# A change to a kernel

A Trainium2 kernel in raw Bass. Each change is traced through the code before it is run; then its result is given, and at the end why.

## The inputs

From the reference program:

~~~python
D_MODEL = 1024
BATCH = 1
SEQ = 512
DEPTH = 1
HEAD_DIM = 64
N_HEADS_A = 8
N_KV_A = 2
N_HEADS_B = 8
N_KV_B = 2
WIDTH_A = N_HEADS_A * HEAD_DIM
WIDTH_B = N_HEADS_B * HEAD_DIM
MIX_WIDTH = WIDTH_A + WIDTH_B
Q_BLOCK = 128
WINDOW = 128
GRID_W = 64
ROPE_THETA = 10000.0
EPS = 1e-6
D_FF = ((8 * D_MODEL + 3 * 256 - 1) // (3 * 256)) * 256
IN_COLS = (N_HEADS_A + 2 * N_KV_A + N_HEADS_B + 2 * N_KV_B) * HEAD_DIM
SPLITS = tuple(int(s) for s in np.cumsum([WIDTH_A, N_KV_A * HEAD_DIM, N_KV_A * HEAD_DIM,
                                           WIDTH_B, N_KV_B * HEAD_DIM])[:])
PLE_DIM = 256
D_POOL = D_MODEL // 2
POOL_WINDOWS = (2, 4, 8, 16)
N_POOL_GROUPS = len(POOL_WINDOWS)
POOL_GROUP_DIM = D_POOL // N_POOL_GROUPS
SB_HEADS = 8
SB_HEAD_DIM = 64
D_SB = SB_HEADS * SB_HEAD_DIM
D_FF_2 = ((8 * D_MODEL // 3 + 255) // 256) * 256
D_IN = D_POOL + 3 * D_SB + 2 * D_MODEL
RMS_EPS = 1e-6
_drawn_inputs = setup_inputs
def setup_inputs(seed=0):
    out = dict(first_inputs(seed))
    for name, value in second_inputs(seed + 1).items():
        if name != "x":
            out[name + "_2"] = value
    return out
def setup_inputs(seed=0):
    import zlib
    import numpy as np
    out = dict(_drawn_inputs(seed))
    spreads = {}
    factors = {'sink_b': 8.0,
     'norm_mix_2': 7.882,
     'pool_scale_2': 8.0,
     'norm_ffn_2': 19.236,
     'norm_ple_2': 64.0,
     'norm_final_2': 7.431,
     'p_2': 3.765,
     'w_ple_gate_2': 5.641,
     'w_ple_proj_2': 3.772}
    for name, (base, spread) in spreads.items():
        noise = np.random.default_rng([zlib.crc32(name.encode()), seed]).standard_normal(out[name].shape)
        drawn = base * np.exp(spread * noise) if base else spread * noise
        out[name] = __import__('jax').numpy.asarray(drawn.astype(out[name].dtype))
    for name, factor in factors.items():
        out[name] = (out[name] * factor).astype(out[name].dtype)
    return out
~~~

## The kernel

This version passes the check below. Parts that the changes do not touch are left out, as marked.

~~~python
D = 1024
S = 512
P = 128
KD = D // P
FF = 2816
KF = FF // P
HD = 64
NH = 8
NB = S // P
EPS = 1e-6
SCALE = HD ** -0.5
POOL_WINDOWS = (2, 4, 8, 16)
# ... lines 13 to 43 left out
G_QN = sum(GAIN_W)
G_KN = G_QN + 1
G_QROT, G_KROT = G_QN + 2, G_QN + 3
G_SINK = G_QN + 4
G_COLS = G_SINK + NH
# ... lines 49 to 51 left out
C_HONE, C_MASK = C1_AT, C1_AT + 2 * P
C_COSA, C_SINA, C_COSB, C_SINB = (C1_AT + 4 * P + S * i for i in range(4))
C_COLS = C_SINB + S
SINK_AT = 3 * P
# ... lines 56 to 67 left out
STEPS = [(0, 2 * c + n, b, 0, NB) for c in range(NH // 2) for b in range(NB) for n in range(2)] + [
    (1, 2 * c + n, b, max(b - 1, 0), min(b + 2, NB)) for c in range(NH // 2) for b in range(NB) for n in range(2)]
def build(nc, xT, x, pT, weights, gains, consts, out):
    import concourse.bass as bass
    from concourse import mybir
    from contextlib import ExitStack
# ... lines 74 to 77 left out
    ctx = ExitStack()
    with ctx:
        def sb(name, shape, dt=f32, stack=ctx):
            return stack.enter_context(nc.sbuf_tensor(name, shape, dt))
        def sem(name):
            return ctx.enter_context(nc.semaphore(name))
        sb("first_row", [P, 224])
        X = sb("X", [P, KD, S])
        with ExitStack() as landing:
            w_raw = [sb(f"w_raw{i}", [P, RAW], stack=landing) for i in range(SLOTS)]
        w_lo = [sb(f"w_lo{i}", [P, RAW], f32r) for i in range(SLOTS)]
        with ExitStack() as attention:
            sb("w_hi_first", [P, 2, RAW], stack=attention)
            PT3 = sb("PT3", [P, NB, S], stack=attention)
        w_hi = [sb(f"w_hi{i}", [P, RAW], f32r) for i in range(SLOTS)]
        with ExitStack() as late_projection:
            sb("PP_front", [P, 4, S], stack=late_projection)
            wl = sb("wl", [P, 4, 2, 2 * P], f32r, late_projection)
        PP = sb("PP", [P, KD, S])
        with ExitStack() as first_block:
            p_hi = sb("p_hi", [P, 2, S], f32r, first_block)
            p_lo = sb("p_lo", [P, 2, S], f32r, first_block)
        OB = sb("OB", [P, 4, S])
        ident = sb("ident", [P, P])
        ones = sb("ones", [P, P])
        gain = sb("gain", [P, G_COLS])
        stat = sb("stat", [P, 5, NB])
        sb("row_end", [P, 16])
        with ExitStack() as mixer:
            wq_raw = sb("wq_raw", [P, 4 * P], stack=mixer)
# ... lines 108 to 115 stand in the diff
        factors_sb = sb("factors_sb", [P, S])
        with ExitStack() as lowpart:
            h_lo = sb("h_lo", [P, KD, S], f32r, lowpart)
        F = sb("F", [P, KD, S])
        with ExitStack() as highpart:
            OT = sb("OT", [P, 8, S], stack=highpart)
        h_hi = sb("h_hi", [P, KD, S], f32r)
        with ExitStack() as st:
            with ExitStack() as st2:
                F1 = sb("F1", [P, KD, S], stack=st2)
                wp_raw = sb("wp_raw", [P, RAW], stack=st2)
                wp_hi = sb("wp_hi", [P, RAW], f32r, st2)
                wp_lo = sb("wp_lo", [P, RAW], f32r, st2)
            QA = sb("QA", [P, NH // 2, S], stack=st)
            QB = sb("QB", [P, NH // 2, S], stack=st)
            KA = sb("KA", [P, 2, S], stack=st)
            KB = sb("KB", [P, 2, S], stack=st)
            prob = sb("prob", [P, 3, S], stack=st)
            VA = sb("VA", [P, NB, P], stack=st)
            VB = sb("VB", [P, NB, P], stack=st)
            with ExitStack() as st2:
                c1 = sb("c1", [P, C_COLS - C1_AT], stack=st2)
            sb("c1_head", [P, C_COSA - C1_AT], stack=st)
            sb("c1_tables", [P, 4 * S], stack=st)
            PT = sb("PT", [P, 2, NB, S], stack=st)
            ysq = sb("ysq", [P, 2, S], stack=st)
            rt = sb("rt", [P, 5, S], stack=st)
            ident_r = sb("ident_r", [P, P], f32r, st)
            mask_r = sb("mask_r", [P, 2, P], f32r, st)
            nmax = sb("nmax", [P, 64], stack=st)
            den = sb("den", [P, 64], stack=st)
            rden = sb("rden", [P, 64], stack=st)
        with ExitStack() as st:
            mid_hi = sb("mid_hi", [P, KF, S], f32r, st)
            mid_lo = sb("mid_lo", [P, KF, S], f32r, st)
        with ExitStack() as st:
            with ExitStack() as st2:
                Q2 = sb("Q2", [P, 4, S], stack=st2)
                K2 = sb("K2", [P, 4, S], stack=st2)
                V2 = sb("V2", [P, NB, S], stack=st2)
                with ExitStack() as st3:
                    E2 = sb("E2", [P, 2, 1280], stack=st3)
                with ExitStack() as st3:
                    A2 = sb("A2", [P, 2, 1280], stack=st3)
                E2_lo = sb("E2_lo", [P, 2, 1280], f32r, st2)
                E2_hi = sb("E2_hi", [P, 2, 1280], f32r, st2)
            with ExitStack() as st2:
                pl_hi = sb("pl_hi", [P, 4, S], f32r, st2)
                pl_lo = sb("pl_lo", [P, 4, S], f32r, st2)
            with ExitStack() as st2:
                m_hi = sb("m_hi", [P, KD, S], f32r, st2)
                m_lo = sb("m_lo", [P, KD, S], f32r, st2)
            sb("mixer_room", [P, 3 * 4 * S + 4 * 1280], stack=st)
            GA = sb("GA", [P, KD, S], stack=st)
            GB = sb("GB", [P, KD, S], stack=st)
# ... lines 171 to 176 stand in the diff
        ps = ctx.enter_context(nc.psum_tensor("ps", [P, 8, S], f32))
        R_BANK, SS_BANK, STEP_BANK = 4, 5, 6
        HSUM_BANK, SIDE_BANK = 6, 7
        raw_landed = [sem(f"raw_landed{i}") for i in range(SLOTS)]
        wp_landed, wp_hi_ready, wp_lo_ready, wl_lo_ready = (
            sem(n) for n in ("wp_landed", "wp_hi_ready", "wp_lo_ready", "wl_lo_ready"))
        gate_ready = sem("gate_ready")
        zeroed = sem("zeroed")
        hi_ready, lo_ready = sem("hi_ready"), sem("lo_ready")
        first_landed = [sem(f"first_landed{q}") for q in range(4)]
        first_hi, first_lo = sem("first_hi"), sem("first_lo")
        wq_landed, wq_hi_ready, wq_lo_ready = (sem(n) for n in ("wq_landed", "wq_hi_ready", "wq_lo_ready"))
        pool_done, pool_out = sem("pool_done"), sem("pool_out")
        group_done = sem("group_done")
        evac_act, evac_dve = sem("evac_act"), sem("evac_dve")
        x_landed = [sem(f"x_landed{i}") for i in range(5)]
        rows_landed = [sem(f"rows_landed{b}") for b in range(NB)]
        gain_landed, c0_landed, c1_landed, c2_landed, p_landed = (
            sem(n) for n in ("gain_landed", "c0_landed", "c1_landed", "c2_landed", "p_landed"))
        p_hi_ready, p_lo_ready = sem("p_hi_ready"), sem("p_lo_ready")
        dve_self, act_self = sem("dve_self"), sem("act_self")
        ysq_ready, hsum_done, hvar_ready, hguess_ready, hroot_ready, hwide_ready, hspread, v_ready = (
            sem(n) for n in ("ysq_ready", "hsum_done", "hvar_ready", "hguess_ready",
                             "hroot_ready", "hwide_ready", "hspread", "v_ready"))
        vtr_done, roped, keys_ready = sem("vtr_done"), sem("roped"), sem("keys_ready")
# ... lines 202 to 210 stand in the diff
        sink_ready = sem("sink_ready")
        sig_ready, merged, m_hi_ready, m_lo_ready = (sem(n) for n in ("sig_ready", "merged", "m_hi_ready", "m_lo_ready"))
        x_new = [sem(f"x_new{i}") for i in range(3)]
        silu_ready, prod_ready, prod_hi, prod_lo = (
            sem(n) for n in ("silu_ready", "prod_ready", "prod_hi_ready", "prod_lo_ready"))
        half_done, half_in, half_added = sem("half_done"), sem("half_in"), sem("half_added")
        x_scaled, last_scaled, turned = sem("x_scaled"), sem("last_scaled"), sem("turned")
        out_ready, out_act, out_stored = sem("out_ready"), sem("out_act"), sem("out_stored")
        class Count:
            def __init__(self, sem, base=0):
                self.sem, self.base = sem, base
            def __call__(self, n):
                return self.sem, self.base + n
# ... lines 224 to 235 left out
        class Norm:
            def __init__(self, n, kind, before):
# ... lines 238 to 242 left out
                tiles = [sq[:, 0, :], sq[:, 1, :], hf[:, 0, :], hf[:, 1, :]]
# ... lines 244 to 297 left out
        PT_slots = [PT[:, 0, :, :], PT[:, 1, :, :], w_raw[2][:, :].rearrange("p (k s) -> p k s", k=NB), PT3[:, :, :]]
        x_rows = PT[:, :, :, :].rearrange("p i b s -> p (i b s)")
        y_last = [sq[:, 1, :], hf[:, 0, :], hf[:, 1, :], sq[:, 0, :]]
# ... lines 301 to 309 left out
        def tr_bank(s):
            return 4 + (s + 1) % 2
        def out_bank(c):
            return 6 if c < 7 else 5
        def roped_upto(j):
            return sum(c not in V1 for c in ORDER1[:j + 1])
        HALF = S // 2
        def half_of(i):
            return slice(i * HALF, (i + 1) * HALF)
        GATE_BANKS, SUM_BANKS = (3, 6), (5, 7)
        TURNED_BANKS = ((0, 3), (1, 5), (4, 6), (2, 7))
        TURNED = [(0, 0), (1, 0), (2, 0), (3, 0), (0, 1), (1, 1), (2, 1), (3, 1)]
        def gcol(name, k):
# ... lines 323 to 328 stand in the diff
            return raw_landed[u % SLOTS], 16 * (u // SLOTS + (u % SLOTS > 0))
        def quarter(t, q):
            return t[:, q * RAW // 4:(q + 1) * RAW // 4]
        def tiles_of(u):
            if U_DOWN1 <= u < U_IN2 or U_DOWN2 <= u < U_PLEG:
                return DOWN_TILES
            return 16
        @block.sync
        def _(sp):
            def load(u):
                slot, width = u % SLOTS, tiles_of(u) * P
                if u >= SLOTS:
                    sp.wait_ge(group_done, USED[u - SLOTS])
                if u == U_OUT1 + 2:
                    sp.wait_ge(av_done, NH)
# ... lines 344 to 353 left out
            for b in range(NB):
# ... lines 355 to 359 left out
            for u in range(U_OUT1 + SLOTS, N_UNITS):
                load(u)
                if u == U_IN2 + SLOTS - 1:
                    sp.dma_start(E2[:, 0, 0:3 * P], consts[:, C_TRI:C_TRI + 3 * P]).then_inc(c2_landed, 16)
# ... lines 364 to 372 left out
            sp.wait_ge(out_stored, 16 * 2 * NB)
        @block.gpsimd
        def _(pool):
            def sum_squares(nm):
                if nm.kind == "split":
                    pool.wait_ge(*nm.before.total(1))
                    pool.wait_ge(*nm.squares(1))
                    for j in range(1, nm.pooled):
                        pool.wait_ge(*nm.squares(j + 1))
                        if j > 1:
                            pool.wait_ge(*nm.summed(j - 1))
                        nc.gpsimd.tensor_tensor(sqsum[:, :], nm.squared[0] if j == 1 else sqsum[:, :], nm.squared[j],
                                                ALU.add).then_inc(nm.summed.sem, 1)
                    return
                if nm.before is not None:
                    pool.wait_ge(*nm.before.total(1))
                nc.gpsimd.memset(sqsum[:, :], 0.0).then_inc(nm.summed.sem, 1)
                for j in range(nm.sums - 1):
                    pool.wait_ge(*nm.squares(j + 1))
# ... lines 392 to 408 stand in the diff
        def _(pe):
            def mm(out, lhsT, rhs, start=True, stop=True, loose=False):
                return nc.tensor.matmul(out, lhsT, rhs, start=start, stop=stop, skip_group_check=loose)
            def three(bank, slot, t, hi, lo, start, stop):
                whi = (wp_hi if slot is None else w_hi[slot])[:, t * P:(t + 1) * P]
                wlo = (wp_lo if slot is None else w_lo[slot])[:, t * P:(t + 1) * P]
                mm(ps[:, bank, :], whi, hi, start, False)
                mm(ps[:, bank, :], whi, lo, False, False)
                return mm(ps[:, bank, :], wlo, hi, False, stop)
            def wait_bank(phase, j):
                if BEFORE[phase, j]:
                    e, n = BEFORE[phase, j]
                    pe.wait_ge(evac_act if e == "A" else evac_dve, n)
            def group(slot, t0, ks, bank, hi, lo, start=True, stop=True, ready=None, hooks={}):
                for n, k in enumerate(ks):
                    if n in hooks:
                        hooks[n]()
                    if ready is not None:
                        pe.wait_ge(ready[0], ready[1] + k + 1)
# ... lines 428 to 430 left out
            def first_units(phase, u, units, ks, hi, lo, readies, before={}, per=2):
                for n, (k, ready) in enumerate(zip(ks, readies)):
                    if n in before:
                        before[n]()
                    pe.wait_ge(*ready)
# ... lines 436 to 456 left out
            def total(nm):
                for src, ready, n in ((sqsum[:, :], nm.summed, nm.n), (sq[:, (nm.n - 1) % 2, :], nm.squares, nm.n)):
                    pe.wait_ge(*ready(n))
                    for b in range(NB):
                        last = mm(ps[:, nm.ss_bank, b * P:(b + 1) * P], src[:, b * P:(b + 1) * P], ones[:, :],
                                  ready is nm.summed and b == 0, True, loose=True)
                last.then_inc(nm.total.sem, 1)
            def sum_part(nm, j):
# ... lines 465 to 468 left out
                src = sqsum[:, :] if j < nm.pooled else nm.squared[j]
                for b in range(NB):
                    last = mm(ps[:, nm.ss_bank, b * P:(b + 1) * P], src[:, b * P:(b + 1) * P], ones[:, :],
                              j < nm.pooled and b == 0, True, loose=True)
# ... lines 473 to 476 left out
            def wide_total(nm):
                pe.wait_ge(*nm.summed(nm.sums))
                mm(ps[:, nm.ss_bank, :], ones[:, :], sqsum[:, :]).then_inc(nm.total.sem, 1)
            def spread(out, b):
                return nc.tensor.transpose(out, stat[:, 3, b:b + 1].to_broadcast([P, P]), ident[:, :])
            def spread_heads(n):
# ... lines 483 to 489 left out
                for b in range(NB):
# ... lines 491 to 493 left out
            def factor(nm):
                pe.wait_ge(*nm.root(1))
                if nm.before is not None:
                    pe.wait_ge(*nm.before.factor_used)
                for b in range(NB):
# ... lines 499 to 501 left out
            def item(j):
                c = ORDER1[j]
                if c in V1:
# ... lines 505 to 507 left out
                    for b in range(NB):
# ... lines 509 to 512 left out
                if c in NORMED:
# ... lines 514 to 519 left out
                    at = C_HONE - C1_AT
                    for b in range(NB):
                        o = 8 * n + 2 * b
                        last = mm(ps[:, HSUM_BANK, o:o + 2], ysq[:, n % 2, b * P:(b + 1) * P], c1[:, at:at + P:HD],
                                  n == 0 and b == 0, True, loose=True)
                    last.then_inc(hsum_done, 1)
            def scores(t):
# ... lines 527 to 544 left out
                at = SINK_AT - w if kind else 0
                if kind:
                    pe.wait_ge(sink_ready, 2 * (t - 16) + 2)
                if kind:
                    for n in range(2):
                        bank = ps[:, (2 * t + n) % 4, at:at + w].rearrange("p (j c) -> p j c", c=P)
                        if k1 - k0 == 3:
                            mm(bank[:, 0:3:2, :], ident_r[:, :], mask_r[:, :, :], True, False, loose=True)
                        elif b:
                            mm(bank[:, 0, :], ident_r[:, :], mask_r[:, 0, :], True, False, loose=True)
                        else:
                            mm(bank[:, 1, :], ident_r[:, :], mask_r[:, 1, :], True, False, loose=True)
                for n in range(2):
                    r = slice(HD * n, HD * n + HD)
                    last = mm(ps[:, (2 * t + n) % 4, at:at + w], q[r, c, b * P:(b + 1) * P],
                              k[r, (c // 2 + n) % 2, k0 * P:k1 * P], kind == 0, True, loose=True)
# ... lines 561 to 563 left out
            for _ in range(WARM):
                mm(ps[:, SIDE_BANK, 0:P], zeros, zeros)
# ... lines 566 to 593 left out
            def weighted(c, n):
                if n == 0:
                    if c == NH - 1:
# ... lines 597 to 602 left out
                order = ([(kb, 0, NB) for kb in range(NB)] if 2 * c < NH else
                         [(1, 0, 3), (0, 0, 2), (2, 1, 4), (3, 2, 4)])
                kb, q0, q1 = order[n]
                for g in (2 * c, 2 * c + 1):
                    r, v, kv = HD * (g % 2), (VA if g < NH else VB), (g % NH) // 4
                    part = mm(ps[r:r + HD, out_bank(c), q0 * P:q1 * P], v[:, kb, kv * HD:(kv + 1) * HD],
                              PT_slots[g % 4][:, kb, q0 * P:q1 * P], n == 0, n == len(order) - 1, loose=True)
# ... lines 610 to 612 left out
            for s, (kind, h, b, k0, k1) in enumerate(STEPS):
# ... lines 614 to 628 left out
                for kb in range(k0, k1):
                    last = nc.tensor.transpose(ps[:, tr_bank(s), (kb - k0) * P:(kb - k0 + 1) * P],
                                               prob[:, s % 3, (kb - k0) * P:(kb - k0 + 1) * P], ident[:, :])
# ... lines 632 to 656 left out
            def ple_late(j):
                pe.wait_ge(wl_lo_ready, 1)
                wait_bank("plel", j)
                for k in range(2):
                    whi, wlo = (wl[:, j, part, k * P:(k + 1) * P] for part in range(2))
                    bank = ps[:, BANK["plel", j], :]
                    mm(bank, whi, p_hi[:, k, :], k == 0, False)
                    mm(bank, whi, p_lo[:, k, :], False, False)
                    last = mm(bank, wlo, p_hi[:, k, :], False, k == 1)
# ... lines 666 to 692 left out
            def vee(i):
# ... lines 694 to 696 left out
                for b in range(NB):
# ... lines 698 to 704 left out
            def pool_map(i, bank):
                pe.wait_ge(wq_lo_ready, 1)
                pe.wait_ge(pl_lo_ready, i + 1)
                wt = slice(i * P, (i + 1) * P)
                mm(ps[:, bank, :], wq_hi[:, wt], pl_hi[:, i, :], True, False)
                mm(ps[:, bank, :], wq_hi[:, wt], pl_lo[:, i, :], False, False)
                mm(ps[:, bank, :], wq_lo[:, wt], pl_hi[:, i, :], False, True).then_inc(pool_done, 1)
            ZAT = [0, 512, 1024, 896]
            Z2 = [ps[:, 3 * n:3 * n + 3, :].rearrange("p b s -> p (b s)") for n in range(2)]
            def both_scores(i):
                if i:
                    pe.wait_ge(a_done, 2 * i)
# ... lines 717 to 727 stand in the diff
                    pe.wait_ge(evac_dve, EVAC["in2", j - 2][1])
                elif j % 4 == 1:
                    pe.wait_ge(ob_ready, (j - 16) // 4)
                else:
                    pe.wait_ge(evac_dve, EVAC["in2", j - (2 if j % 4 == 2 else 1)][1])
                if j % 2 == 0:
                    pe.wait_ge(lo_ready, U_IN2 + j // 2)
                group((U_IN2 + j // 2) % SLOTS, j % 2 * KD, KS, BANK["in2", j], h_hi, h_lo)
            def cumulate(h):
                Z = Z2[h % 2]
# ... lines 738 to 750 stand in the diff
                pe.wait_ge(a_done, 2 * i + 2)
                pe.wait_ge(pool_out, i + 1)
                for kb in range(NB):
                    for n in range(2):
                        w, r, h = S - kb * P, slice(HD * n, HD * n + HD), 2 * i + n
                        last = mm(ps[r, 7, kb * P:S], V2[:, kb, h * HD:(h + 1) * HD],
                                  A2[:, n, ZAT[kb]:ZAT[kb] + w], kb == 0, kb == 3, loose=True)
                last.then_inc(av2_done, 1)
            pe.wait_ge(c2_ready, 2)
            for i in range(NH // 2):
                both_scores(i)
                gate_chunk(16 + 4 * i)
# ... lines 763 to 784 left out
            sqsum_all = sqsum[:, :]
            def final_part(i, src):
                for b in (2 * i, 2 * i + 1):
                    last = mm(ps[:, SUM_BANKS[i], b * P:(b + 1) * P], src[:, b * P:(b + 1) * P], ones[:, :],
                              src is sqsum_all and b == 2 * i, True, loose=True)
# ... lines 790 to 799 left out
            for i in range(2):
                bank = ps[:, GATE_BANKS[i], half_of(i)]
                for k in KS:
                    t = slice((KD + k) * P, (KD + k + 1) * P)
                    mm(bank, w_hi[slot][:, t], h_hi[:, k, half_of(i)], k == 0, False)
                    mm(bank, w_hi[slot][:, t], h_lo[:, k, half_of(i)], False, False)
                    last = mm(bank, w_lo[slot][:, t], h_hi[:, k, half_of(i)], False, k == KD - 1)
# ... lines 807 to 810 left out
            square = sq[:, 1, :]
# ... lines 812 to 815 left out
            final_part(0, sq[:, 0, :])
            final_part(1, sq[:, 0, :])
# ... lines 818 to 835 left out
        def _(act):
# ... lines 837 to 841 left out
            def af(out, in_, func, **kw):
                return nc.scalar.activation(out, in_, func, **kw)
            def split(u):
                slot, width = u % SLOTS, tiles_of(u)
                act.wait_ge(*landed(u))
                af(w_hi[slot][:, 0:width * P], w_raw[slot][:, 0:width * P], ACT.Copy).then_inc(hi_ready, 1)
# ... lines 848 to 857 left out
            def high_one(nm, dst, k, n0):
                act.wait_ge(*nm.f32(k + 1))
                af(dst[:, n0 + k, :], hf[:, k % 2, :], ACT.Copy).then_inc(nm.hi.sem, 1)
# ... lines 861 to 863 left out
            def late_part(nm, name, k):
                af(h_hi[:, k, :], X[:, k, :], ACT.Copy, scale=gcol(name, k)).then_inc(nm.hi.sem, 1)
# ... lines 866 to 875 left out
            for k in range(KD):
                if k < 2 or k % 2 == 0:
                    act.wait_ge(x_landed[k if k < 2 else k // 2 + 1], 16)
                af(h_hi[:, k, :], X[:, k, :], ACT.Copy, scale=gcol("norm_mix_pre", k)).then_inc(n_mix_pre.hi.sem, 1)
                if k % 2 == 0:
                    act.wait_ge(first_landed[k // 2], 16)
                    af(quarter(w_hi[0], k // 2), quarter(w_raw[0], k // 2), ACT.Copy).then_inc(first_hi, 1)
            split(1)
            def vee_block(j, b):
                c = ORDER1[j]
                v = af((VA if c == 5 else VB)[:, b, :], ps[:, vee_bank(j), b * P:(b + 1) * P], ACT.Copy,
                       scale=stat[:, 3, b:b + 1])
                if b == NB - 1:
                    v.then_inc(v_ready, 1)
            def finish(j):
                c = ORDER1[j]
                if c in V1:
                    act.wait_ge(vtr_done, V1.index(c) + 1)
                    act.wait_ge(*n_mix_pre.root(1))
                    for b in range(NB):
# ... lines 896 to 901 left out
            def widen(j):
# ... lines 903 to 906 left out
                af(rt[:, 2 + n % 2, :].rearrange("p (c h) -> p c h", h=HD),
                   head_stat(3, n).unsqueeze(2).to_broadcast([P, 2 * NB, HD]), ACT.Copy).then_inc(hwide_ready, 1)
            def swap_keys(j):
                c = ORDER1[j]
                if c in (4, 10):
                    k = KA if c == 4 else KB
                    act.wait_ge(roped, ROPED.index(c) + 1)
                    for i in range(2):
                        last = af(k[HD * (1 - i):HD * (2 - i), 1, :], k[HD * i:HD * i + HD, 0, :], ACT.Copy)
                    last.then_inc(keys_ready, 1)
            def row_squares(b):
# ... lines 918 to 920 left out
                if b == NB - 1:
                    row.then_inc(n_mix_pre.total.sem, 1)
            def evacuate(j):
# ... lines 924 to 932 left out
                af(y_of(j), ps[:, BANK["in1", j], :], ACT.Copy).then_inc(evac_act, 1)
            for j in range(LATE1):
# ... lines 935 to 941 left out
                if j == 2:
                    for b in range(NB):
# ... lines 944 to 952 left out
                if j == 5:
                    act.wait_ge(p_landed, 16)
                    af(p_hi[:, :, :], hf[:, :, :], ACT.Copy).then_inc(p_hi_ready, 1)
                if j == 6:
                    act.wait_ge(c0_landed, 32)
                    act.wait_ge(c1_landed, 16)
                    af(ident_r[:, :], ident[:, :], ACT.Copy).then_inc(masks_ready, 1)
                    af(mask_r[:, :, :], c1[:, C_MASK - C1_AT:C_MASK - C1_AT + 2 * P].rearrange("p (m c) -> p m c", m=2),
                       ACT.Copy).then_inc(masks_ready, 1)
            widen(LATE1 - 2)
            def copy_pt(s):
# ... lines 964 to 969 left out
                af(PT_slots[(2 * c + s % 2) % 4][:, k0:k1, b * P:(b + 1) * P],
                   ps[:, tr_bank(s), 0:n * P].rearrange("p (b c) -> p b c", b=n), ACT.Copy).then_inc(pt_ready, 1)
            def copy_out(c):
                act.wait_ge(av_done, c + 1)
                af(OT[:, c, :], ps[:, out_bank(c), :], ACT.Copy).then_inc(ot_ready, 1)
# ... lines 975 to 977 left out
            def exponential(s):
# ... lines 979 to 983 left out
                at = SINK_AT + 1 - w if kind else 0
                af(prob[:, s % 3, 0:w], ps[:, s % 4, at:at + w], ACT.Exp, bias=nmax[:, s:s + 1],
                   accum_out=den[:, s:s + 1]).then_inc(exp_done, 1)
            for s in range(len(STEPS)):
# ... lines 988 to 1007 left out
                if LATE_V <= s < LATE_V + NB:
# ... lines 1009 to 1028 left out
            af(wp_hi[:, 0:RAW // 2], wp_raw[:, 0:RAW // 2], ACT.Copy).then_inc(wp_hi_ready, 1)
            af(wl[:, :, 0, :], wp_raw[:, RAW // 2:RAW].rearrange("p (c x) -> p c x", c=4), ACT.Copy
               ).then_inc(wp_hi_ready, 1)
            for j in range(KD):
                act.wait_ge(group_done, GROUP["out1", j])
                square(n_mix_post, j, ps[:, j % 4, :])
                af(F1[:, j, :], ps[:, j % 4, :], ACT.Copy).then_inc(evac_act, 1)
# ... lines 1036 to 1038 left out
            def ple_out(phase, j):
                act.wait_ge(group_done, GROUP[phase, j])
                af(PP[:, j + 4 * (phase == "plel"), :], ps[:, BANK[phase, j], :], ACT.Copy).then_inc(evac_act, 1)
# ... lines 1042 to 1051 left out
            def ffn(phase, u_ff, mids0, nm, wide):
                for i in range(KF // 2):
                    if i or not wide:
                        split(u_ff + 2 * i + 2)
                    for c in range(2):
                        act.wait_ge(evac_dve, EVAC[phase, 4 * i + c][1])
                        af(sq[:, c, :], sq[:, c, :], ACT.Silu).then_inc(silu_ready, 1)
                    for c in range(2):
                        act.wait_ge(prod_ready, mids0 + 2 * i + 1 + c)
                        af(mid_hi[:, 2 * i + c, :], hf[:, c, :], ACT.Copy).then_inc(prod_hi, 1)
# ... lines 1062 to 1070 left out
            def down1(j):
                square(n_ffn_post, j, ps[:, j % 2, :])
                af(F[:, j, :], ps[:, j % 2, :], ACT.Copy).then_inc(evac_act, 1)
# ... lines 1074 to 1087 left out
            def finish_vee(i):
                act.wait_ge(v2tr_done, i + 1)
                af(V2[:, :, i * P:(i + 1) * P], ps[:, 4 + i % 2, :].rearrange("p (b c) -> p b c", b=NB),
                   ACT.Copy).then_inc(v2_ready, 1)
            for u in range(2, 8):
                split(U_IN2 + u + 2)
                if u == 3:
                    act.wait_ge(wq_landed, 16)
                    af(wq_hi[:, :], wq_raw[:, :], ACT.Copy).then_inc(wq_hi_ready, 1)
                if u == 2:
                    act.wait_ge(c2_landed, 32)
                    af(c2[:, 0:3 * P], E2[:, 0, 0:3 * P], ACT.Copy).then_inc(c2_ready, 1)
                    af(c2[:, 3 * P:4 * P], ident[:, :], ACT.Copy).then_inc(c2_ready, 1)
# ... lines 1101 to 1103 left out
            Z2 = [ps[:, 3 * n:3 * n + 3, :].rearrange("p b s -> p (b s)")[:, 0:1280] for n in range(2)]
            def copy_ob(c):
                act.wait_ge(av2_done, c + 1)
                af(OB[:, c, :], ps[:, 7, :], ACT.Copy).then_inc(ob_ready, 1)
            def pl_high(i):
                act.wait_ge(pooled, i + 1)
                af(pl_hi[:, i, :], UP[:, i, :], ACT.Copy).then_inc(pl_hi_ready, 1)
            def pool_scaled(i):
                act.wait_ge(pool_done, i + 1)
                af(UP[:, i, :], ps[:, 7, :], ACT.Copy, scale=gcol("pool_scale_2", i)
                   ).then_inc(pool_out, 1)
            def ya_high(i):
                act.wait_ge(pool_out, i + 1)
                act.wait_ge(group_done, GROUP["in2", 31])
                af(h_hi[:, i, :], UP[:, i, :], ACT.Copy).then_inc(ya_hi, 1)
            act.wait_ge(c2_ready, 2)
            for i in range(NH // 2):
                if i:
                    copy_ob(i - 1)
                act.wait_ge(z_done, i + 1)
                for n in range(2):
                    e = E2[:, n, :]
                    link(af(e, Z2[n], ACT.Abs))
# ... lines 1127 to 1134 stand in the diff
                af(A2[:, 0, :], Z2[0], ACT.Exp).then_inc(a_done, 1)
                act.wait_ge(cum_done, 2 * i + 2)
                af(A2[:, 1, :], Z2[1], ACT.Exp).then_inc(a_done, 1)
                pool_scaled(i)
                split(U_IN2 + 8 + 2 * i + 3)
            for i in range(4):
                ya_high(i)
            def yb_high(i):
                act.wait_ge(ob_ready, i + 1)
                act.wait_ge(group_done, GROUP["in2", 31])
                af(h_hi[:, 4 + i, :], OB[:, i, :], ACT.Copy).then_inc(yb_hi, 1)
            copy_ob(3)
            for i in range(4):
# ... lines 1148 to 1157 left out
            for j in range(KD):
                act.wait_ge(merged, j + 1)
                af(m_hi[:, j, :], GB[:, j, :], ACT.Copy).then_inc(m_hi_ready, 1)
# ... lines 1161 to 1178 left out
            def scale_x(k):
                af(XG[:, k, :], X[:, k, :], ACT.Copy, scale=gcol("norm_final_2", k)).then_inc(x_scaled, 1)
            def turned_out(b, part):
                act.wait_ge(turned, TURNED.index((b, part)) + 1)
                af(OUT[:, b, part, :], ps[:, TURNED_BANKS[b][part], :], ACT.Copy, scale=stat[:, 3, b:b + 1]
# ... lines 1184 to 1197 left out
            def half_square(i):
# ... lines 1199 to 1201 left out
                af(sq[:, 1, half_of(i)], X[:, KD - 1, half_of(i)], ACT.Square).then_inc(n_final.squares.sem, 1)
# ... lines 1203 to 1221 left out
        def _(dve):
# ... lines 1223 to 1231 left out
            def ts(out, a, s1, op0, s2=None, op1=None):
                return (nc.vector.tensor_scalar(out, a, s1, s2, op0, op1) if op1 is not None
# ... lines 1234 to 1236 left out
            def low(out, full, hi):
                return tt(out, full, hi.bitcast(f32), ALU.subtract)
            def split(u):
                slot, width = u % SLOTS, tiles_of(u)
                dve.wait_ge(hi_ready, u)
                low(w_lo[slot][:, 0:width * P], w_raw[slot][:, 0:width * P], w_hi[slot][:, 0:width * P]
                    ).then_inc(lo_ready, 1)
            def refine(out, v, r0):
                link(stt(out, v, -0.5, r0, ALU.mult, ALU.mult))
                link(tt(out, out, r0, ALU.mult))
                return stt(out, out, 1.5, r0, ALU.add, ALU.mult)
            def variance(nm, width=D):
                dve.wait_ge(*nm.total(1))
                ts(stat[:, 0, :], ps[:, nm.ss_bank, 0:S:P], 1.0 / width, ALU.mult, EPS, ALU.add
                   ).then_inc(nm.var.sem, 1)
            def wide_factors(nm):
                dve.wait_ge(*nm.total(1))
                ts(hf[:, 0, :], ps[:, nm.ss_bank, :], -0.5 / D, ALU.mult, -0.5 * EPS, ALU.add).then_inc(nm.var.sem, 1)
# ... lines 1255 to 1257 left out
                stt(factors_sb[:, :], hf[:, 0, :], 1.5, hf[:, 1, :], ALU.add, ALU.mult).then_inc(nm.f32.sem, 1)
# ... lines 1259 to 1269 left out
            def apply_low(nm, dst_hi, dst_lo, k, n0):
                dve.wait_ge(*nm.hi(k + 1))
                low(dst_lo[:, n0 + k, :], hf[:, k % 2, :], dst_hi[:, n0 + k, :]).then_inc(nm.lo.sem, 1)
# ... lines 1273 to 1282 left out
            def scaled(bank, out, scale=None):
                if scale is None:
                    return tt(out, bank, factors_sb[:, :], ALU.mult)
                return stt(out, bank, scale, factors_sb[:, :], ALU.mult, ALU.mult)
            def apply_post(nm, f, name, added, late, late_name, u_split):
                dve.wait_ge(*nm.factor(1))
                for k in range(KD + 1):
# ... lines 1290 to 1297 left out
                    if k < KD:
                        dve.wait_ge(*nm.f32(k + 1))
                        tt(X[:, k, :], X[:, k, :], step, ALU.add).then_inc(x_new[0], 1)
# ... lines 1301 to 1303 left out
            for k in range(KD):
                late_low(n_mix_pre, "norm_mix_pre", k)
                if k % 2 == 0:
                    dve.wait_ge(first_hi, k // 2 + 1)
                    low(quarter(w_lo[0], k // 2), quarter(w_raw[0], k // 2), quarter(w_hi[0], k // 2)
                        ).then_inc(first_lo, 1)
            split(1)
            def scale_tables():
                dve.wait_ge(*n_mix_pre.factor(1))
                for at in (C_COSB - C1_AT, C_SINB - C1_AT):
                    last = tt(c1[:, at:at + S], c1[:, at:at + S], ps[:, SIDE_BANK, :], ALU.mult)
# ... lines 1315 to 1329 left out
            def first_factors():
                dve.wait_ge(*n_mix_pre.total(1))
                ts(stat[:, 0, :], stat[:, 4, :], 1.0 / D, ALU.mult, EPS, ALU.add).then_inc(n_mix_pre.var.sem, 1)
# ... lines 1333 to 1336 left out
            def rope(j, ahead=False):
# ... lines 1338 to 1341 left out
                cos, sin = (at - C1_AT for at in ((C_COSA, C_SINA) if normed else (C_COSB, C_SINB)))
                at = G_KN if key else G_QN
                scale, scale_rot = ((gain[:, at:at + 1], gain[:, at + 2:at + 3]) if normed else
                                    (1.0, 1.0) if key else (SCALE, SCALE))
                before = ORDER1[j - 1] if ORDER1[j - 1] in NORMED else None
                if before is None and j > 1:
# ... lines 1348 to 1352 left out
                if normed:
                    n = NORMED.index(c)
                    dve.wait_ge(hsum_done, n + 1)
                    stt(head_stat(0, n), ps[:, HSUM_BANK, 8 * n:8 * n + 8], 1.0 / HD, eps_columns, ALU.mult, ALU.add
# ... lines 1357 to 1359 left out
                if before is not None:
                    finish_normed(j - 1)
                out = y_of(j)
                if not normed:
                    dst = KB[:, 0, :] if key else QB[:, c - 6, :]
                    tt(dst, straight, crossed, ALU.add).then_inc(roped, 1)
                    return
                link(tt(out, straight, crossed, ALU.add))
                dve.wait_ge(hguess_ready, n + 1)
                refine(head_stat(3, n), head_stat(0, n), head_stat(2, n)).then_inc(hroot_ready, 1)
            def late_rope(j, part):
# ... lines 1371 to 1381 left out
                else:
                    dve.wait_ge(dve_self, late_marks[j])
                    tt(QB[:, ORDER1[j] - 6, :], straight, crossed, ALU.add).then_inc(roped, 1)
# ... lines 1385 to 1390 left out
            for j in range(1, LATE1 - 1):
# ... lines 1392 to 1396 left out
                if j == 6:
                    dve.wait_ge(p_hi_ready, 1)
                    low(p_lo[:, :, :], hf[:, :, :], p_hi[:, :, :]).then_inc(p_lo_ready, 1)
            def negmax(s):
# ... lines 1401 to 1404 left out
                at, end = (SINK_AT - (k1 - k0) * P, SINK_AT + 1) if kind else (0, S)
                nc.vector.tensor_reduce(nmax[:, s:s + 1], ps[:, s % 4, at:end], AX.X, ALU.max,
                                        negate=True).then_inc(nmax_ready, 1)
            def normalise(s):
# ... lines 1409 to 1411 left out
                if s + 4 < 64 and STEPS[s + 4][0]:
                    at = G_SINK + STEPS[s + 4][1]
                    nc.vector.tensor_copy(ps[:, s % 4, SINK_AT:SINK_AT + 1], gain[:, at:at + 1]).then_inc(sink_ready, 1)
# ... lines 1415 to 1446 left out
            for u in range(UNITS_OUT1):
                split(U_OUT1 + u + 2)
                if u == 0:
                    dve.wait_ge(wp_hi_ready, 1)
                    low(wp_lo[:, 0:RAW // 2], wp_raw[:, 0:RAW // 2], wp_hi[:, 0:RAW // 2]).then_inc(wp_lo_ready, 1)
                    dve.wait_ge(wp_hi_ready, 2)
                    low(wl[:, :, 1, :], wp_raw[:, RAW // 2:RAW].rearrange("p (c x) -> p c x", c=4), wl[:, :, 0, :]
# ... lines 1454 to 1457 left out
            def ffn(phase, u_ff, mids0, nm, wide):
                wide_factors(nm)
                for i in range(KF // 2):
                    if i or not wide:
                        split(u_ff + 2 * i + 2)
                    for c in range(2):
# ... lines 1464 to 1466 left out
                        scaled(ps[:, BANK[phase, 4 * i + c], :], sq[:, c, :]).then_inc(evac_dve, 1)
                    for c in range(2):
# ... lines 1469 to 1474 left out
                        tt(hf[:, c, :], hf[:, c, :], sq[:, c, :], ALU.mult).then_inc(prod_ready, 1)
                    for c in range(2):
                        dve.wait_ge(prod_hi, mids0 + 2 * i + 1 + c)
                        low(mid_lo[:, 2 * i + c, :], hf[:, c, :], mid_hi[:, 2 * i + c, :]).then_inc(prod_lo, 1)
# ... lines 1479 to 1496 left out
            for u in range(2, 8):
# ... lines 1498 to 1500 left out
                if u == 3:
                    dve.wait_ge(wq_hi_ready, 1)
                    low(wq_lo[:, :], wq_raw[:, :], wq_hi[:, :]).then_inc(wq_lo_ready, 1)
            def pool_group(g):
# ... lines 1505 to 1508 left out
                while step < w:
                    dst = hf[:, n % 2, :]
                    nc.vector.tensor_copy(dst[:, 0:step], src[:, 0:step])
                    link(tt(dst[:, step:S], src[:, step:S], src[:, 0:S - step], ALU.add))
                    src, step, n = dst, 2 * step, n + 1
                tmp = hf[:, n % 2, 0:PADW]
                link(tt(tmp, src[:, 0:PADW], inv_count[:, g * PADW:(g + 1) * PADW], ALU.mult))
                tt(u[:, 0:PADW], tmp, u[:, 0:PADW], ALU.subtract)
                stt(u[:, PADW:S], src[:, PADW:S], 1.0 / w, u[:, PADW:S], ALU.mult, ALU.subtract
                    ).then_inc(pooled, 1)
            dve.wait_ge(evac_dve, EVAC["in2", 15][1])
            dve.wait_ge(v2tr_done, 4)
            dve.wait_ge(c2_landed, 32)
            Z2 = [ps[:, 3 * n:3 * n + 3, :].rearrange("p b s -> p (b s)")[:, 0:1280] for n in range(2)]
            def softplus(h):
                dve.wait_ge(ln_done, h + 1)
                e = E2[:, h % 2, :]
# ... lines 1526 to 1532 stand in the diff
                softplus(2 * i)
                chunk2(j)
                softplus(2 * i + 1)
                softplus_low(2 * i)
                softplus_low(2 * i + 1)
                chunk2(j + 1)
                dve.wait_ge(pl_hi_ready, i + 1)
                low(pl_lo[:, i, :], UP[:, i, :], pl_hi[:, i, :]).then_inc(pl_lo_ready, 1)
                split(U_IN2 + 8 + 2 * i + 2)
                chunk2(j + 2)
                split(U_IN2 + 8 + 2 * i + 3)
                chunk2(j + 3)
            for j in range(4):
                dve.wait_ge(ya_hi, j + 1)
                low(h_lo[:, j, :], UP[:, j, :], h_hi[:, j, :]).then_inc(ya_lo, 1)
            for i in range(4):
                dve.wait_ge(yb_hi, i + 1)
                low(h_lo[:, 4 + i, :], OB[:, i, :], h_hi[:, 4 + i, :]).then_inc(yb_lo, 1)
# ... lines 1551 to 1556 left out
            for j in range(KD):
# ... lines 1558 to 1561 left out
                tt(GB[:, j, :], GB[:, j, :], GA[:, j, :], ALU.add).then_inc(merged, 1)
                dve.wait_ge(m_hi_ready, j + 1)
                low(m_lo[:, j, :], GB[:, j, :], m_hi[:, j, :]).then_inc(m_lo_ready, 1)
                if j % 4 == 3:
                    split(U_BRB + j // 4 + 2)
            for j in range(KD):
                dve.wait_ge(group_done, GROUP["out2", j])
                tt(X[:, j, :], X[:, j, :], ps[:, j % 4, :], ALU.add).then_inc(evac_dve, 1)
# ... lines 1570 to 1575 left out
            for j in range(KD):
# ... lines 1577 to 1579 left out
                tt(X[:, j, :], X[:, j, :], ps[:, j % 2, :], ALU.add).then_inc(evac_dve, 1)
# ... lines 1581 to 1589 left out
            def gate_out(j):
                dve.wait_ge(gate_ready, j + 1)
                link(tt(hf[:, j % 2, :], hf[:, j % 2, :], PP[:, j, :], ALU.mult))
                tt(X[:, j, :], X[:, j, :], hf[:, j % 2, :], ALU.add).then_inc(x_new[1], 1)
# ... lines 1594 to 1606 left out
            def half_gate_out(i):
# ... lines 1608 to 1610 left out
                tt(X[:, KD - 1, h], X[:, KD - 1, h], hf[:, 1, h], ALU.add).then_inc(half_added, 1)
            def half_variance(i):
                b = slice(2 * i, 2 * i + 2)
                dve.wait_ge(*n_final.total(i + 1))
                ts(stat[:, 0, b], ps[:, SUM_BANKS[i], 2 * i * P:2 * i * P + 2 * P:P], 1.0 / D, ALU.mult, EPS, ALU.add).then_inc(n_final.var.sem, 1)
# ... lines 1616 to 1634 left out
            tt(sq[:, 1, half_of(1)], X[:, KD - 1, half_of(1)], X[:, KD - 1, half_of(1)], ALU.mult
# ... lines 1636 to 1674 left out
def tiles(w, order=None):
    k, n = w.shape
    t = w.reshape(k // P, P, n // P, P).transpose(2, 0, 1, 3)
    return t if order is None else t[order]
# ... lines 1679 to 1682 left out
def pack_pairs(a, b):
    import numpy as np
    return np.stack([pack(tiles(a), 16), pack(tiles(b), 16)], 1).reshape(-1, P, RAW)
def kernel(**inputs):
# ... lines 1687 to 1714 left out
    cols.append(np.broadcast_to(a["sink_b"].reshape(1, NH), (P, NH)))
# ... lines 1716 to 1730 left out
~~~

## The check

Each version is built for the chip and then run in the instruction-level simulator with its race detector on. The run must end, and the outputs must be finite and agree with the reference within bounds. A version can fail by a data race, a semaphore race, a deadlock, NaN or inf, wrong values, a read of memory that it has not written, or a refusal by the build. The simulator fills memory that was never written with NaN and refuses most reads of bytes that still belong to an earlier tile. The race detector takes semaphore waits and drains, with what follows from them, as order. Queue order serves between TensorE's matmuls and transposes, except in the row-tile case below; on another engine it does not order a compute instruction's write after an earlier compute instruction's read, whatever the distance. It also counts as data races, when nothing orders them, two engines on one PSUM bank and 32-partition quadrant, reads included; two matmuls from different row tiles of one tiling mode into one bank and quadrant; and two Pool instructions in which different Q7 cores both read or both write the same 16 partitions, the cores being counted from each operand's start partition. A wait on an engine's compute instruction covers its earlier compute instructions. Most reads of SBUF or PSUM bytes last written under another tensor's name are refused, padding included.

## Change 1, to the kernel above

~~~diff
--- before.py
+++ after.py
@@ -108,8 +108,12 @@
         with ExitStack() as mixer:
             wq_lo = sb("wq_lo", [P, 4 * P], f32r, mixer)
             wq_hi = sb("wq_hi", [P, 4 * P], f32r, mixer)
+        with ExitStack() as stick_breaking:
+            later_low = sb("later_low", [P, 2, S], f32r, stick_breaking)
         sq = sb("sq", [P, 2, S])
         hf = sb("hf", [P, 2, S])
+        with ExitStack() as stick_breaking:
+            later_hi_even = sb("later_hi_even", [P, 3 * P], f32r, stick_breaking)
         sqsum = sb("sqsum", [P, S])
         with ExitStack() as shared:
             diag = sb("diag", [P, NB, P], stack=shared)
@@ -171,6 +175,7 @@
             UP = sb("UP", [P, 4, S], stack=st)
             inv_count = sb("inv_count", [P, 4 * PADW], stack=st)
             c2 = sb("c2", [P, 4 * P], f32r, st)
+            later_hi_odd = sb("later_hi_odd", [P, 3 * P], f32r, st)
         with ExitStack() as st:
             OUT = sb("OUT", [P, NB, 2, S], stack=st)
             XG = sb("XG", [P, KD, S], stack=st)
@@ -202,9 +207,11 @@
         masks_ready, s_done, nmax_ready, exp_done, pn_ready, tr_done, pt_ready, av_done, ot_ready = (
             sem(n) for n in ("masks_ready", "scores_done", "negmax_ready", "exp_done", "prob_normed", "transposed",
                              "pt_ready", "av_done", "ot_ready"))
-        z_done, ln_done, sp_ready, sp_masked, cum_done, a_done, av2_done, ob_ready = (
-            sem(n) for n in ("z_done", "ln_done", "sp_ready", "sp_masked", "cum_done", "a_done", "av2_done", "ob_ready"))
+        z_done, ln_done, sp_ready, cum_done, a_done, av2_done, ob_ready = (
+            sem(n) for n in ("z_done", "ln_done", "sp_ready", "cum_done", "a_done", "av2_done", "ob_ready"))
         c2_ready, sp_hi, sp_lo = sem("c2_ready"), sem("sp_hi"), sem("sp_lo")
+        later_part, later_ready, later_hi_ready, later_lo_ready = (
+            sem(n) for n in ("later_part", "later_ready", "later_hi_ready", "later_lo_ready"))
         v2tr_done, v2_ready = sem("v2tr_done"), sem("v2_ready")
         pooled, pl_hi_ready, pl_lo_ready = sem("pooled"), sem("pl_hi_ready"), sem("pl_lo_ready")
         ya_ready, ya_hi, ya_lo, yb_hi, yb_lo = (sem(n) for n in ("ya_ready", "ya_hi", "ya_lo", "yb_hi", "yb_lo"))
@@ -323,6 +330,11 @@
             c = GAIN_AT[name] + k
             return gain[:, c:c + 1]
         X_PARTS = [(0, 1), (1, 2), (2, 4), (4, 6), (6, 8)]
+        later = sq[:, :, 0:3 * P]
+        def later_hi(h):
+            return later_hi_even[:, :] if h % 2 == 0 else later_hi_odd[:, :]
+        def later_lo(h):
+            return later_low[:, h % 2, 0:3 * P]
         def store(b, part):
             return out[b * P:(b + 1) * P, part * S:(part + 1) * S], OUT[:, b, part, :]
         def landed(u):
@@ -392,17 +404,20 @@
                     pool.wait_ge(*nm.summed(j + 1))
                     nc.gpsimd.tensor_tensor(sqsum[:, :], sqsum[:, :], sq[:, j % 2, :], ALU.add
                                             ).then_inc(nm.summed.sem, 1)
-            def zero_masked(t):
-                for at in (0, 512, 896, 1024):
-                    v = t[:, at:at + P]
-                    last = nc.gpsimd.affine_select(out=v, in_=v, compare_op=ALU.is_gt, fill=0.0, base=0,
-                                                   pattern=[[1, P]], channel_multiplier=-1)
-                return last
+            def later_sums(h):
+                e, t = E2[:, h % 2, :], later[:, h % 2, :]
+                pool.wait_ge(sp_ready, h + 1)
+                nc.gpsimd.tensor_tensor(t[:, 2 * P:3 * P], e[:, 1024 + P:1024 + 2 * P], e[:, 896:896 + P], ALU.add
+                                        ).then_inc(later_part, 1)
+                nc.gpsimd.tensor_tensor(t[:, 0:P], e[:, 512 + P:512 + 2 * P], e[:, 1024:1024 + P], ALU.add)
+                pool.wait_ge(later_part, h + 1)
+                nc.gpsimd.tensor_tensor(t[:, P:2 * P], e[:, 512 + 2 * P:512 + 3 * P], t[:, 2 * P:3 * P], ALU.add
+                                        ).then_inc(later_ready, 1)
             for nm in norms[1:7]:
                 sum_squares(nm)
             for h in range(NH):
-                pool.wait_ge(sp_ready, h + 1)
-                zero_masked(E2[:, h % 2, :]).then_inc(sp_masked, 1)
+                later_sums(h)
+            pool.wait_ge(cum_done, NH)
             for nm in norms[7:]:
                 sum_squares(nm)
         @block.tensor
@@ -717,11 +732,17 @@
                 else:
                     pe.wait_ge(evac_dve, EVAC["in2", 13][1])
                     pe.wait_ge(v2_ready, 4)
+                identity, mask = c2[:, 3 * P:4 * P], c2[:, 2 * P:3 * P]
+                for n in range(2):
+                    middle = ps[:, 3 * n + 1, :].rearrange("p (j c) -> p j c", c=P)
+                    mm(Z2[n][:, 0:P], identity, mask, True, False, loose=True)
+                    mm(middle[:, 0:4:3, :], identity, mask.unsqueeze(1).to_broadcast([P, 2, P]), True, False, loose=True)
+                    mm(Z2[n][:, 1024:1024 + P], identity, mask, True, False, loose=True)
                 for kb in range(NB):
                     for n in range(2):
                         w, r = S - kb * P, slice(HD * n, HD * n + HD)
                         last = mm(Z2[n][:, ZAT[kb]:ZAT[kb] + w], K2[r, i, kb * P:(kb + 1) * P], Q2[r, i, kb * P:S],
-                                  kb < 3, True, loose=True)
+                                  False, True, loose=True)
                 last.then_inc(z_done, 1)
             def gate_chunk(j):
                 if j < 18:
@@ -738,13 +759,19 @@
                 for ready, e in ((sp_hi, E2_hi[:, h % 2, :]), (sp_lo, E2_lo[:, h % 2, :])):
                     pe.wait_ge(ready, h + 1)
                     for kb in range(NB):
-                        for later in range(kb, NB):
-                            w = S - later * P
-                            o = ZAT[kb] + (later - kb) * P
-                            last = mm(Z[:, o:o + w], c2[:, 0:P] if later == kb else c2[:, P:2 * P],
-                                      e[:, ZAT[later]:ZAT[later] + w], False, True, loose=True)
-                for kb in range(NB):
-                    last = mm(Z[:, ZAT[kb]:ZAT[kb] + P], c2[:, 3 * P:4 * P], c2[:, 2 * P:3 * P], False, True,
+                        w = S - kb * P
+                        mm(Z[:, ZAT[kb]:ZAT[kb] + w], c2[:, 0:P], e[:, ZAT[kb]:ZAT[kb] + w], False, True, loose=True)
+                    for kb in range(NB - 1):
+                        o = ZAT[kb] + P
+                        mm(Z[:, o:o + P], c2[:, P:2 * P], e[:, ZAT[kb + 1]:ZAT[kb + 1] + P], False, True, loose=True)
+                    if ready is sp_hi:
+                        pe.wait_ge(later_hi_ready, h + 1)
+                        t = later_hi(h)
+                    else:
+                        pe.wait_ge(later_lo_ready, h + 1)
+                        t = later_lo(h)
+                    mm(Z[:, 2 * P:4 * P], c2[:, P:2 * P], t[:, 0:2 * P], False, True, loose=True)
+                    last = mm(Z[:, ZAT[1] + 2 * P:ZAT[1] + 3 * P], c2[:, P:2 * P], t[:, 2 * P:3 * P], False, True,
                               loose=True)
                 last.then_inc(cum_done, 1)
             def both_outputs(i):
@@ -1127,8 +1154,10 @@
                     link(af(e, e, ACT.Exp, scale=-1.0))
                     af(e, e, ACT.Ln, bias=1.0).then_inc(ln_done, 1)
                 for n in range(2):
-                    act.wait_ge(sp_masked, 2 * i + n + 1)
+                    act.wait_ge(sp_ready, 2 * i + n + 1)
                     af(E2_hi[:, n, :], E2[:, n, :], ACT.Copy).then_inc(sp_hi, 1)
+                    act.wait_ge(later_ready, 2 * i + n + 1)
+                    af(later_hi(2 * i + n), later[:, n, :], ACT.Copy).then_inc(later_hi_ready, 1)
                 pl_high(i)
                 split(U_IN2 + 8 + 2 * i + 2)
                 act.wait_ge(cum_done, 2 * i + 1)
@@ -1526,7 +1555,10 @@
                 stt(e, Z2[h % 2], 0.0, e, ALU.max, ALU.add).then_inc(sp_ready, 1)
             def softplus_low(h):
                 dve.wait_ge(sp_hi, h + 1)
+                dve.wait_ge(later_ready, h + 1)
                 low(E2_lo[:, h % 2, :], E2[:, h % 2, :], E2_hi[:, h % 2, :]).then_inc(sp_lo, 1)
+                dve.wait_ge(later_hi_ready, h + 1)
+                low(later_lo(h), later[:, h % 2, :], later_hi(h)).then_inc(later_lo_ready, 1)
             for i in range(NH // 2):
                 j = 16 + 4 * i
                 pool_group(i)
~~~

### Trace

1. The hunks, in order.
 - Allocation: `later_low` [P,2,S] f32r in a short stack just before `sq`, and `later_hi_even` [P,3P] f32r in a short stack just before `sqsum`. `later_hi_odd` [P,3P] goes after `c2`.
 - Semaphores: `sp_masked` goes; `later_part`, `later_ready`, `later_hi_ready`, `later_lo_ready` come.
 - Views: `later = sq[:, :, 0:3 * P]`, `later_hi(h)`, `later_lo(h)`.
 - Pool: `zero_masked` becomes `later_sums`, three adds per head, then `pool.wait_ge(cum_done, NH)`.
 - PE `both_scores`: mask matmuls first in banks 3n, 3n+1, 3n+2; the score matmuls no longer start.
 - PE `cumulate`: diagonal, neighbour and summed products; the trailing mask matmuls go.
 - ACT: waits on `sp_ready`, and copies `later` to `later_hi`.
 - DVE: `softplus_low` also waits on `later_ready` and writes `later_lo`.

2. Scores, facts. ZAT = [0, 512, 1024, 896]. The masked blocks are columns 0:128 (bank 3n), 512:640 and 896:1024 (blocks 0 and 3 of bank 3n+1), and 1024:1152 (bank 3n+2). `middle[:, 0:4:3, :]` selects blocks 0 and 3. Does the start in each bank reach every later write? The Trainium skill's PSUM page says a first matmul clears the bits of its whole bank and quadrants, and later ones overwrite where the bit is clear and add where it is set. So kb = 0 adds on 0:128 and overwrites 128:512; kb = 1 adds on 512:640 and overwrites 640:896; kb = 3 adds on 896:1024; kb = 2 adds on 1024:1152 and overwrites 1152:1280. The mask matmuls use K = 128 and the two row halves go to separate bank triples. This closes.

3. Masked softplus. With a large negative mask, Abs, Exp(-x), Ln(1+x) give 0, and `stt(e, Z2[h % 2], 0.0, e, ALU.max, ALU.add)` gives 0 in the masked places. The old fill was 0 too. The mask values and whether they cover the diagonal are set in left-out lines. The same `c2[:, 2 * P:3 * P]` was previously added to the same four blocks, so its shape fits.

4. Sums, by hand. E2 blocks (key, query): 512 is (1,1), 640 is (1,2), 768 is (1,3), 1024 is (2,2), 1152 is (2,3), 896 is (3,3).
 t[2P:3P] = (2,3)+(3,3). t[0:P] = (1,2)+(2,2). t[P:2P] = (1,3)+t[2P:3P].
 For kb = 0, queries 2 and 3 take t[0:2P] at Z[256:512]. For kb = 1, query 3 takes t[2P:3P] at 512+256 = 768. Neighbours: kb = 0 at 128 takes (1,1); kb = 1 at 640 takes (2,2); kb = 2 at 1152 takes (3,3). All pairs of the old double loop are covered once. Closed.

5. Semaphores on Pool. `later_part` counts one per head, and the third add waits for h+1 before reading the first add's output. `later_ready` is on the third add, and a wait on it covers the second. ACT and DVE wait for h+1. Head 2 needs `sp_ready` 3, hence `ln_done` 3, which ACT raises in iteration 1 after `cum_done` 2 in iteration 0; E2, `later` and the hi parts of heads 0 and 1 are then spent. Is there a cycle? Pool waits for DVE's softplus, ACT for Pool, DVE for both in that order; PE waits for both parts. No cycle appears in the printed lines.

6. Address of the new names. After `row_end`, three short stacks open and close: `wq_raw` (512 words), then `wq_lo` and `wq_hi` (512 + 512), then the new `later_low` (1024). Then `sq` [P,2,512] is allocated for good. Each short stack gives its bytes back on exit, so all begin at one base B:
 `wq_lo` is B+0:512, `wq_hi` is B+512:1024, `later_low` is B+0:1024, `sq` is B+0:1024.
 The in-place `low(wq_lo[:, :], wq_raw[:, :], wq_hi[:, :])` and the similar `later_lo` over `later` fit this layout.
 Therefore `later[:, 0, :]` is `wq_lo` columns 0:384 and `later[:, 1, :]` is `wq_hi` columns 0:384.

7. Is the `wq` pair dead by then? It is written at u == 3 of `for u in range(2, 8)`, ahead of the stick-breaking loop. Its reader is `pool_map(i, bank)`:
 `pe.wait_ge(pl_lo_ready, i + 1)`, then `mm(ps[:, bank, :], wq_hi[:, wt], pl_hi[:, i, :], True, False)` with wt = i*128:(i+1)*128, and `wq_lo[:, wt]` too.
 DVE raises `pl_lo_ready` only after `softplus_low(2 * i)` and `softplus_low(2 * i + 1)`. For i = 0 that means `later_ready` has reached 2, so Pool has written both halves of `sq[:, :, 0:384]`, and DVE has written `later_low` on both halves.
 `pool_map(0)` thus reads `wq_hi[:, 0:128]` = B+512:640, last written as `later_low[:, 1, 0:128]`, and `wq_lo[:, 0:128]` = B+0:128, last written as `later_low[:, 0, 0:128]`. Both are under another tensor's name.
 The call site of `pool_map` is left out, but its own wait makes the order certain, and ACT's `pool_scaled(i)` in the loop waits for `pool_done`, so it does run. Nothing printed rewrites `wq` in between.

8. Could a race be met before that? Pool's first write over `wq_lo` follows DVE's own `low` for `wq_lo` through `sp_ready`, and that `low` had waited for `wq_hi_ready`. DVE's write of `later_low` waits for `later_hi_ready`, so ACT's read is over. PE's `pool_map(0)` is ordered behind all of these through `pl_lo_ready`. So the read is well ordered and simply meets the wrong owner. Middle trip i = 1 reads 128:256 and i = 2 reads 256:384, also overwritten; only i = 3, columns 384:512, is untouched.

9. The remaining places. `later_hi_even` shares `sqsum`; Pool's `cum_done` wait for 8 stands before the next writes of `sqsum` by `sum_squares`. `later_hi_odd` has its own bytes after `c2`, 1536 bytes per partition; whether that fits depends on left-out sizes. The new f32r matmul operands have f32r writers.

10. Weighing. The certain fault is that the new scratch lies on the pool mixer weights while they are still to be read. If the bytes were read regardless, values would be wrong, but the check refuses a read of bytes last written under another name, at the first `pool_map(0)`. The forecast is a refused read of another tensor's bytes.

Verdict before the run: it reads memory that it has not written, or goes out of bounds (chance of passing: 4 in 100).

### Result

The version read memory that it had not written, or went out of bounds.

~~~text
RuntimeError: Attempt to read data for sbuf tensor wq_hi (id: 32) accessed memory that's potentially conflicting with
  - later_low (line 81, 
~~~

## Trying a fix

Steps 6 and 7 found it: the message's `wq_hi` (id 32) is the operand read, and `later_low` the owner, with line 81 belonging to that owner; the rest is cut. Both `later_low` and `later` must leave `sq`; `hf` is idle after each `pool_group(i)`.

~~~diff
--- before.py
+++ after.py
@@ -109,7 +109,7 @@
             wq_lo = sb("wq_lo", [P, 4 * P], f32r, mixer)
             wq_hi = sb("wq_hi", [P, 4 * P], f32r, mixer)
+        sq = sb("sq", [P, 2, S])
         with ExitStack() as stick_breaking:
             later_low = sb("later_low", [P, 2, S], f32r, stick_breaking)
-        sq = sb("sq", [P, 2, S])
         hf = sb("hf", [P, 2, S])
         with ExitStack() as stick_breaking:
@@ -331,5 +331,5 @@
             return gain[:, c:c + 1]
         X_PARTS = [(0, 1), (1, 2), (2, 4), (4, 6), (6, 8)]
-        later = sq[:, :, 0:3 * P]
+        later = hf[:, :, 0:3 * P]
         def later_hi(h):
             return later_hi_even[:, :] if h % 2 == 0 else later_hi_odd[:, :]
~~~

The weights keep `sq`'s bytes. `sp_ready` puts Pool behind `pool_group(i)`; before `pool_group(i + 1)`, DVE's second `split` waits on `hi_ready`, which ACT raises after `cum_done` 2 * i + 2, so PE's reads are over. `pool_group` writes `hf` before reading it. Space is unchanged. The risk is a left-out use of `hf`, likely in `chunk2`, or a hidden later fault; passing is favoured. Chance of passing: 85 in 100.

The patched version passed the check.

The pass confirms the cause: with both scratch names on `hf`, the weights keep their bytes, and the pair stays ordered in the simulator; the patched version was not run on a chip. It cures the fault, adds no wait and keeps the whole change. That `hf` is idle after `pool_group(i)` leaned on left-out lines, `chunk2` among them; the run met no conflict there. The two edits were tested only together.

## Why change 1 failed

The check refuses most reads of bytes last written under another tensor's name, this matmul's among them, however well the waits order them. Before the change the weights were safe because, between their making at `u == 3` and the last `pool_map`, nothing in the printed loop wrote the bytes of `sq`.

A chip would be harmed too (not run): by the code the waits order the overwrite before the read, so the matmul would use scratch as weights.

The trace in hindsight. Steps 6 and 7 decided it and hold: the word ranges place the scratch on both weight tensors, and `pl_lo_ready` puts the overwrite before the read. Step 7 rested on a left-out call site of `pool_map` but closed it with the function's own wait. Step 3 left the mask values to unprinted lines; the patched version keeps the mask-first scores, the sums and the semaphores, so for the check that doubt is settled. Step 9's space doubt about `later_hi_odd` is settled too, since the failing version was built and got as far as a read.

To carry over. When a change adds scratch in a short stack that closes before a lasting tensor, or reuses that tensor as scratch, work out the word range and list every earlier tenant with its last reader. A tensor finished long before may still be read inside the loop that uses the scratch.
